# A change to a kernel

A Trainium2 kernel in raw Bass. Each change is traced through the code before it is run; then its result is given, and at the end why.

## The inputs

From the reference program:

~~~python
D_MODEL = 1024
BATCH = 1
SEQ = 128
DEPTH = 1
DEC_BATCH = 1
DEC_SEQ = 256
PAST_LEN = 128
GRID_W = 64
N_HEADS = 8
HEAD_DIM = 64
V_DIM = 2 * HEAD_DIM
AXIS_DIM = HEAD_DIM // 2
ROPE_THETA = 10000.0
N_FOURIER_GROUPS = 4
FOURIER_GROUP = D_MODEL // N_FOURIER_GROUPS
D_FF = 2816
N_EXPERTS = 8
TOP_K = 2
Q_BLOCK = 128
EPS = 1e-6
SUBLN_EPS = 1e-5
N_MOD = 6
LAMBDA_INIT_0 = 0.8 - 0.6 * math.exp(-0.3 * 0)
kernel_name = "hybrid_diffattn_fnet_prefix_diffusion_step"
F32 = jnp.float32
_drawn_inputs = setup_inputs
def setup_inputs(seed: int = 0) -> dict:
    key = jax.random.key(seed)
    ks = iter(jax.random.split(key, 40))
    nrm = lambda shape, s: jax.random.normal(next(ks), shape, F32) * s
    gain = lambda n: 1.0 + 0.02 * jax.random.normal(next(ks), (n,), F32)
    d = D_MODEL
    inv_d = d ** -0.5
    return {
        "x_prompt": nrm((BATCH, SEQ, d), 1.0),
        "x_sample": nrm((DEC_BATCH, DEC_SEQ, d), 1.0),
        "c": nrm((DEC_BATCH, d), 1.0),
        "cache_k_0": nrm((DEC_BATCH, PAST_LEN, N_HEADS, 2 * HEAD_DIM), 1.0),
        "cache_v_0": nrm((DEC_BATCH, PAST_LEN, N_HEADS, V_DIM), 1.0),
        "c_ctx": nrm((d,), 1.0),
        "ada_w_0": nrm((d, N_MOD * d), 0.5 * inv_d),
        "ada_b_0": nrm((N_MOD * d,), 0.02),
        "norm1_g_0": gain(d),
        "norm2_g_0": gain(d),
        "w_qkv_0": nrm((d, 3 * N_HEADS * 2 * HEAD_DIM), inv_d),
        "lambda_q1_0": nrm((HEAD_DIM,), 0.1),
        "lambda_k1_0": nrm((HEAD_DIM,), 0.1),
        "lambda_q2_0": nrm((HEAD_DIM,), 0.1),
        "lambda_k2_0": nrm((HEAD_DIM,), 0.1),
        "subln_g_0": gain(V_DIM),
        "w_o_0": nrm((N_HEADS * V_DIM, d), inv_d),
        "w_gu_0": nrm((d, 2 * D_FF), inv_d),
        "w_down_0": nrm((D_FF, d), D_FF ** -0.5),
        "ada_w_1": nrm((d, N_MOD * d), 0.5 * inv_d),
        "ada_b_1": nrm((N_MOD * d,), 0.02),
        "norm1_g_1": gain(d),
        "norm2_g_1": gain(d),
        "w_fourier_1": nrm((d, d), inv_d),
        "w_router_1": nrm((d, N_EXPERTS), inv_d),
        "w_gu_e_1": nrm((N_EXPERTS, d, 2 * D_FF), inv_d),
        "w_down_e_1": nrm((N_EXPERTS, D_FF, d), D_FF ** -0.5),
        "final_norm_g": gain(d),
    }
def setup_inputs(seed=0):
    import zlib
    import numpy as np
    out = dict(_drawn_inputs(seed))
    spreads = {}
    factors = {'norm1_g_0': 3.117,
     'norm2_g_0': 5.082,
     'lambda_k1_0': 3.571,
     'lambda_q2_0': 3.299,
     'lambda_k2_0': 4.447,
     'subln_g_0': 8.0,
     'norm1_g_1': 52.994,
     'norm2_g_1': 8.987,
     'final_norm_g': 9.599,
     'cache_k_0': 8.0,
     'cache_v_0': 8.0}
    for name, (base, spread) in spreads.items():
        noise = np.random.default_rng([zlib.crc32(name.encode()), seed]).standard_normal(out[name].shape)
        drawn = base * np.exp(spread * noise) if base else spread * noise
        out[name] = __import__('jax').numpy.asarray(drawn.astype(out[name].dtype))
    for name, factor in factors.items():
        out[name] = (out[name] * factor).astype(out[name].dtype)
    return out
~~~

## The kernel

This version passes the check below. Parts that the changes do not touch are left out, as marked.

~~~python
from contextlib import ExitStack
import numpy as np
import concourse.bass as bass
from concourse import mybir
F32 = mybir.dt.float32
F32R = mybir.dt.float32r
I32 = mybir.dt.int32
U32 = mybir.dt.uint32
ALU = mybir.AluOpType
ACT = mybir.ActivationFunctionType
AX = mybir.AxisListType
P = 128
D = 1024
# ... lines 14 to 19 stand in the diff
D_FF = 2816
N_EXP = 8
FFC = D_FF // 256
# ... lines 23 to 25 left out
SCALE = HD ** -0.5
HALF = 512
UNIT = 2048
RAW = 6
RING = 3
def ffn_units():
    out = []
    for c in range(FFC):
        out += [("gu", c, 0), ("gu", c, 1)]
        if c:
            out.append(("down", c - 1, 0))
# ... lines 37 to 61 stand in the diff
SPLIT_AT = [u for u, it in enumerate(STREAM) if it[0] != "ada"]
ADA_AT = [u for u, it in enumerate(STREAM) if it[0] == "ada"]
QKV0, WO0 = 0, len(QKV_UNITS)
FFN0 = WO0 + 4
WF0 = FFN0 + NU
# ... lines 67 to 70 left out
PER_PAIR = 2 * NU
# ... lines 72 to 78 left out
def build(nc, t):
    with ExitStack() as ctx:
        def sb(name, shape, dt=F32, stack=ctx):
            return stack.enter_context(nc.sbuf_tensor(name, shape, dt))
        def sem(name):
            return ctx.enter_context(nc.semaphore(name))
        ps = ctx.enter_context(nc.psum_tensor("ps", [P, 8, HALF], F32))
        raw = sb("raw", [P, RAW, UNIT])
# ... lines 87 to 93 stand in the diff
        tri = sb("tri", [P, P])
        ones = sb("ones", [P, 1])
# ... lines 96 to 100 left out
        modv = sb("modv", [P, 6, 2, KC, 2])
        mod_a = sb("mod_a", [P, 4, KC, 2])
# ... lines 103 to 153 left out
            return (sb("qT", [P, 2, TOK], F32, s), sb("kT", [P, 2, HALF], F32, s),
                    sb("prob", [P, 2, 2, TOK], F32, s), sb("amap", [P, 2, TOK], F32, s),
                    sb("aT", [P, 2, TOK], F32, s))
        h_hi, h_lo = over(phase_h)
        qT, kT, prob, amap, aT = over(phase_attn)
        def dense(s):
            sb("skip_h", [P, 2, KC, TOK], F32, s)
            h32 = sb("h32", [P, KC, TOK], F32, s)
# ... lines 162 to 171 left out
            with ExitStack() as q:
                ff_hi = sb("ff_hi", [P, 2, 2, TOK], F32R, q)
                ff_lo = sb("ff_lo", [P, 2, 2, TOK], F32R, q)
                tnh = sb("tnh", [P, 2, TOK], F32, q)
                hb = sb("hb", [P, 2, TOK], F32, q)
# ... lines 177 to 181 left out
        def one_or_other(s):
            with ExitStack() as q:
                xe = sb("xe", [P, 2, 2, KC, P], F32R, q)
            with ExitStack() as q:
                more = (sb("x_tok", [P, KC, P], F32, q), sb("x_hT", [P, 2, P], F32, q), sb("x_y", [P, D], F32, q))
# ... lines 187 to 199 left out
        qbuf = xn
        obuf = xn
        yacc = xn
        f_cos = xn
        final_g = mrow[:, 0:2, :].rearrange("p a n -> p (a n)")
        raw_loaded = [sem(f"raw_loaded{i}") for i in range(RAW)]
        hi_ready, lo_ready, unit_used, ada_used = map(sem, ("hi_ready", "lo_ready", "unit_used", "ada_used"))
# ... lines 207 to 219 stand in the diff
        o_sq, o_sum, o_ms, o_rs, on_ready = map(sem, ("o_sq", "o_sum", "o_ms", "o_rs", "on_ready"))
        gbc_ps, gbc_sb, proj_acc = map(sem, ("gbc_ps", "gbc_sb", "proj_acc"))
        tanh_ready, ffh_ready, ffhi_ready, fflo_ready, y_ps, y_added = map(
            sem, ("tanh_ready", "ffh_ready", "ffhi_ready", "fflo_ready", "y_ps", "y_added"))
        dft1_ps, dft1_act, dft1_dve, dft2_ps, ft_hi, ft_lo = map(
            sem, ("dft1_ps", "dft1_act", "dft1_dve", "dft2_ps", "ft_hi", "ft_lo"))
        logit_ps, logit_sb, r_neg, r_exp, mask_ready, pos_ps, pos_sb, gate_ready = map(
            sem, ("logit_ps", "logit_sb", "r_neg", "r_exp", "mask_ready", "pos_ps", "pos_sb", "gate_ready"))
        tokT_ps, tok_hi_ready, tok_lo_ready, zeroed = map(sem, ("tokT_ps", "tok_hi_ready", "tok_lo_ready", "zeroed"))
        cols_ready, sel_ready, selT_ps, selT_sb, rows_ps, rows_sb, xe_ps, xe_hi_ready, xe_lo_ready = map(
            sem, ("cols_ready", "sel_ready", "selT_ps", "selT_sb", "rows_ps", "rows_sb", "xe_ps", "xe_hi_ready",
# ... lines 231 to 262 left out
        def nth(i, j, c):
            return 2 * FFC * i + FFC * j + c
# ... lines 265 to 270 stand in the diff
                dst = slot_view(slot, kind)
                if kind == "ada":
# ... lines 273 to 284 left out
            for u, (kind, a, b) in enumerate(STREAM):
                if u >= RAW:
                    before = u - RAW
# ... lines 288 to 334 left out
        def wait_moe_loaded(eng, i, m):
            s = (MOE_U0 + m) % RAW
            more = moe_slot_total[s] * (m // PER_PAIR)
            eng.wait_ge(raw_loaded[s], moe_loaded[m % PER_PAIR] + more + moe_slot_total[s] * i)
        @block.gpsimd
        def _(pool):
            def load_bias(g):
# ... lines 342 to 348 stand in the diff
            load_bias(0)
            for r, name in enumerate(("lambda_q1_0", "lambda_k1_0", "lambda_q2_0", "lambda_k2_0")):
                pool.dma_start(lamv[:, r, :], t[name].partition_broadcast(P)).then_inc(lam_loaded, 16)
# ... lines 352 to 391 left out
            def norm_pool(n):
                for k in range(TILES):
                    pool.wait_ge(ssq_ready, 3 * n + k + 1)
                    pool.tensor_scalar(msq[:, n, k:k + 1], ssq[:, n, k:k + 1], 1.0 / D, EPS,
                                       ALU.mult, ALU.add).then_inc(msq_ready, 1)
                    pool.wait_ge(msq_ready, 3 * n + k + 1)
                    pool.tensor_tensor(rstd[:, n, k:k + 1], msq[:, n, k:k + 1], mhalf[:, 0:1],
                                       ALU.pow).then_inc(rstd_ready, 1)
# ... lines 400 to 410 stand in the diff
            pool.dma_start(iota[:], t["iota"]).then_inc(route_loaded, 16)
# ... lines 412 to 422 stand in the diff
                                   ALU.mult, ALU.add).then_inc(o_ms, 1)
                pool.wait_ge(o_ms, k + 1)
# ... lines 425 to 442 stand in the diff
            act.dma_start(ident[:], t["ident"]).then_inc(ident_loaded, 16)
            row = 0
            for name, n in (("c_ctx", 8), ("c", 8), ("norm1_g_0", 8), ("norm2_g_0", 8),
                            ("norm1_g_1", 8), ("norm2_g_1", 8), ("subln_g_0", 1)):
                src = t[name] if name != "c" else t[name].rearrange("b n -> (b n)")
                act.dma_start(vecs[row:row + n, :], src.rearrange("(k p) -> k p", p=P)).then_inc(vecs_loaded, 16)
# ... lines 449 to 451 left out
            def split_hi(s):
                u = SPLIT_AT[s]
                wait_loaded(act, u)
                if s >= RING:
                    act.wait_ge(unit_used, s - RING + 1)
                act.activation(ring_hi[:, s % RING, :], raw[:, u % RAW, :], ACT.Copy).then_inc(hi_ready, 1)
            def x_ready(n, k):
                if n == 0:
                    act.wait_ge(x_loaded, 32)
                else:
                    act.wait_ge(x_upd, 6 * n - 3 + k + 1)
            def norm_act(n, turned, split, gate_no):
                for k in range(TILES):
                    x_ready(n, k)
                    act.activation(xn[:, k, :], x[:, k, :], ACT.Square,
                                   accum_out=ssq[:, n, k:k + 1]).then_inc(ssq_ready, 1)
# ... lines 468 to 480 stand in the diff
                act.wait_ge(x_upd, 6 * q) if q else act.wait_ge(o_sb, 24)
                for j in range(4):
                    act.wait_ge(gbc_ps, 4 * q + j + 1)
# ... lines 484 to 486 left out
            act.activation(cond_t[:].rearrange("p c k -> p (c k)"), vecsT[:, 0:16], ACT.Tanh,
                           scale=0.5).then_inc(cond_tanh, 1)
# ... lines 489 to 495 stand in the diff
                if s + 2 < len(QKV_UNITS):
                    split_hi(QKV0 + s + 2)
# ... lines 498 to 512 left out
            def exps(i):
                n = P if i % 3 == 0 else TOK
                act.wait_ge(negmax, i + 1)
                if i >= 2:
                    act.wait_ge(a_ready, i - 1)
                for m in range(2):
                    ins = act.activation(prob[:, i % 2, m, 0:n], ps[:, 2 * (i % 2) + m, 0:n], ACT.Exp,
                                         bias=nmx[:, i % 2, m:m + 1], scale=SCALE,
                                         accum_out=sums[:, i % 2, m:m + 1])
                ins.then_inc(exp_done, 1)
            def map_turned(i):
                n = P if i % 3 == 0 else TOK
                act.wait_ge(aT_ps, i + 1)
                if i >= 2:
                    act.wait_ge(o_ps, i - 1)
# ... lines 528 to 556 stand in the diff
                    if c:
                        act.wait_ge(ffh_ready, 2 * c)
                    for j in range(2):
                        act.activation(tnh[:, j, :], ps[:, 2 * j, 0:TOK], ACT.Tanh, scale=0.5).then_inc(tanh_ready, 1)
                    if c >= 2:
                        act.wait_ge(unit_used, FFN0 + FFN_UNITS.index(("down", c - 2, 0)) + 1)
# ... lines 563 to 568 stand in the diff
                act.wait_ge(dft1_ps, n + 1)
# ... lines 570 to 577 stand in the diff
            for s in range(2):
                split_hi(WF0 + s + 2)
# ... lines 580 to 613 left out
            with act.Fori(0, PAIRS) as i:
# ... lines 615 to 620 left out
                for m in range(PER_PAIR + 1):
                    if m:
                        j, (kind, c, kh) = (m - 1) // NU, FFN_UNITS[(m - 1) % NU]
                        if kind == "gu" and kh == 1:
                            act.wait_ge(unit_used, MOE0 + m + PER_PAIR * i)
                            act.activation(et[:, par(j, c), :], ps[:, par(j, c), 0:256], ACT.Tanh,
                                           scale=0.5).then_inc(et_ready, 1)
# ... lines 628 to 679 left out
        def _(dve):
# ... lines 681 to 685 left out
            def split_lo(s):
                u = SPLIT_AT[s]
                dve.wait_ge(hi_ready, s + 1)
                dve.tensor_tensor(ring_lo[:, s % RING, :], raw[:, u % RAW, :],
                                  ring_hi[:, s % RING, :].bitcast(F32), ALU.subtract).then_inc(lo_ready, 1)
# ... lines 691 to 702 left out
            for r in range(2):
                dve.tensor_tensor_reduce(junk[:], lamv[:, 2 * r, :], lamv[:, 2 * r + 1, :], 1.0, 0.0,
                                         ALU.mult, ALU.add, lams[:, r:r + 1]).then_inc(lam_sum, 1)
                dve.wait_ge(lam_sum, r + 1)
            dve.wait_ge(lam_exp, 1)
            link(dve.tensor_scalar(lam[:], lams[:, 2:3], lams[:, 3:4], LAMBDA_INIT, ALU.subtract, ALU.add))
# ... lines 709 to 715 stand in the diff
                for c in range(2):
                    ins = dve.tensor_copy(
                        modv[:, g, :, :, c].rearrange("p v (h q) -> p (v h) q", h=2).rearrange("p j q -> p q j"),
                        src[:, :, :, c])
# ... lines 720 to 726 stand in the diff
                    dve.tensor_tensor(h_lo[:, :, k * P:(k + 1) * P], h32[:, :, k * P:(k + 1) * P],
                                      h_hi[:, :, k * P:(k + 1) * P].bitcast(F32), ALU.subtract).then_inc(hlo_ready, 1)
                return low
            def norm_dve(n, turned, split):
                gs, vs, gc, vc, row = NORMS[n]
                dve.wait_ge(modv_ready, max(gs, gc) + 1)
# ... lines 733 to 735 left out
                ins.then_inc(mod_a_ready, 1)
                dve.wait_ge(mod_a_ready, n + 1)
# ... lines 738 to 746 stand in the diff
                    if k:
                        low(k - 1)
                low(TILES - 1)
            norm_dve(0, 0, 0)
            def rope(n):
                buf = (qbuf, kbuf)[n // 2]
                for k in (1, 2):
# ... lines 754 to 761 left out
                    for f in range(2):
                        for a in range(2):
                            ins = dve.tensor_tensor(halves(g8(rope_b[:]))[:, :, a, f, :], halves(g8(xs))[:, :, a, 1 - f, :],
                                                    halves(table(sin))[:, :, a, f, :], ALU.mult)
# ... lines 766 to 789 stand in the diff
                link(dve.tensor_reduce(mx[:, i % 2, :], ps[:, 2 * (i % 2):2 * (i % 2) + 2, 0:n], AX.X, ALU.max))
                dve.tensor_scalar(nmx[:, i % 2, :], mx[:, i % 2, :], -SCALE, None, ALU.mult).then_inc(negmax, 1)
            def difference(i):
                n = P if i % 3 == 0 else TOK
                dve.wait_ge(exp_done, i + 1)
                link(dve.reciprocal(rs[:, i % 2, :], sums[:, i % 2, :]))
                link(dve.tensor_scalar(l1[:, i % 2:i % 2 + 1], rs[:, i % 2, 1:2], lam[:, 0:1], None, ALU.mult))
                link(dve.tensor_scalar(prob[:, i % 2, 1, 0:n], prob[:, i % 2, 1, 0:n], l1[:, i % 2:i % 2 + 1], None, ALU.mult))
                if i >= 2:
                    dve.wait_ge(aT_ps, i - 1)
                dve.scalar_tensor_tensor(amap[:, i % 2, 0:n], prob[:, i % 2, 0, 0:n], rs[:, i % 2, 0:1],
                                         prob[:, i % 2, 1, 0:n], ALU.mult, ALU.subtract).then_inc(a_ready, 1)
# ... lines 802 to 820 stand in the diff
                                  ALU.add).then_inc(o_sum, 1)
            for k in range(TILES):
                dve.wait_ge(o_rs, k + 1)
                dve.tensor_tensor(obuf[:, k, :].rearrange("p (h d) -> p h d", d=P),
                                  obuf[:, k, :].rearrange("p (h d) -> p h d", d=P),
                                  o_rstd[:, k, :].unsqueeze(2).to_broadcast([P, HEADS, P]),
                                  ALU.mult).then_inc(on_ready, 1)
            low = low_parts(1)
            for k in range(TILES):
                dve.wait_ge(xT_ps, 3 + k + 1)
                dve.wait_ge(o_sum, TILES)
                for q in range(2):
                    ins = dve.tensor_scalar(h32[:, 4 * q:4 * q + 4, k * P:(k + 1) * P],
# ... lines 834 to 841 stand in the diff
                for k in range(TILES):
                    if k < 2:
# ... lines 844 to 848 left out
                    cols = slice(n * HALF, (n + 1) * HALF)
                    link(dve.tensor_tensor(xn[:, k, cols], ps[:, n * 3 + k, :], gbc[:, COND[k], cols], ALU.mult))
                    dve.tensor_tensor(x[:, k, cols], x[:, k, cols], xn[:, k, cols], ALU.add).then_inc(x_upd, 1)
# ... lines 852 to 861 stand in the diff
                    dve.wait_ge(y_ps, 5 * c + n + 1)
                else:
                    dve.wait_ge(unit_used, FFN0 + FFN_UNITS.index(("down", c, 0)) + 1)
                dst = yacc[:, k, half * HALF:(half + 1) * HALF]
                if c == 0:
                    dve.tensor_copy(dst, ps[:, 4 + n % 3, :]).then_inc(y_added, 1)
# ... lines 868 to 882 stand in the diff
                        if c:
                            dve.wait_ge(fflo_ready, 2 * (c - 1) + j + 1)
                        link(dve.scalar_tensor_tensor(hb[:, j, :], tnh[:, j, :], 1.0, ps[:, 2 * j, 0:TOK],
# ... lines 886 to 904 stand in the diff
                for n in range(2):
                    for k in range(TILES):
                        cols = slice(n * HALF, (n + 1) * HALF)
                        link(dve.tensor_tensor(buf[:, k, cols], buf[:, k, cols], gbc[:, COND[k], cols], ALU.mult))
                        dve.tensor_tensor(x[:, k, cols], x[:, k, cols], buf[:, k, cols], ALU.add).then_inc(x_upd, 1)
# ... lines 910 to 977 left out
            for n in range(2 * TILES):
                dve.wait_ge(tok_hi_ready, n + 1)
                cols = slice((n % 2) * HALF, (n % 2 + 1) * HALF)
# ... lines 981 to 985 left out
            def combine(e, k):
                for half in range(2):
                    n = 2 * k + half
                    cols = slice(half * HALF, (half + 1) * HALF)
# ... lines 990 to 1037 left out
            with dve.If(blocks > 0):
                with dve.Fori(0, EXTRA) as b:
# ... lines 1040 to 1055 left out
                    for n in range(6):
                        k, half = n // 2, n % 2
                        cols = slice(half * HALF, (half + 1) * HALF)
# ... lines 1059 to 1071 left out
        def _(pe):
# ... lines 1073 to 1076 left out
            def ada_unit(g, k):
                n = KC * g + k
                u = ADA_AT[n]
                wait_loaded(pe, u)
                if k == 0 and g:
                    pe.wait_ge(modv_ready, g)
                for j in range(4):
                    ins = pe.matmul(ps[32 * j:32 * j + 32, 7, :], cond[:, k, :],
                                    raw[:, u % RAW, j * HALF:(j + 1) * HALF], start=(k == 0), stop=(k == KC - 1))
                ins.then_inc(ada_used, 1)
# ... lines 1087 to 1093 stand in the diff
            pe.transpose(ps[:, 6, 0:49], vecs[:], ident[0:49, 0:49]).then_inc(vecsT_ps, 1)
            pe.wait_ge(cond_ready, 1)
# ... lines 1096 to 1109 stand in the diff
                    for q in range(KC):
                        ins = pe.transpose(ps[:, 2 * k + q // 4, (q % 4) * P:(q % 4 + 1) * P],
                                           xn[:, k, q * P:(q + 1) * P], ident[:])
                    ins.then_inc(xT_ps, 1)
# ... lines 1114 to 1126 stand in the diff
                pe.wait_ge(lo_ready, first + s + 1)
                slot = (first + s) % RING
                for k in range(TILES):
                    if hsem is not None:
                        pe.wait_ge(hsem, hbase + k + 1)
                    for q in range(4):
                        kc = kh * 4 + q
                        cols = slice(k * P, (k + 1) * P)
# ... lines 1135 to 1139 left out
                ins.then_inc(unit_used, 1)
            for s, (_, n, kh) in enumerate(QKV_UNITS):
# ... lines 1142 to 1161 stand in the diff
                h, k = i // 3, i % 3
                pe.wait_ge(qT_sb, h + 1)
                pe.wait_ge(kT_sb, h + 1)
                if i >= 2:
                    pe.wait_ge(exp_done, i - 1)
                keys = slice(0, P) if k == 0 else slice(P, HALF)
                for m in range(2):
                    rows = slice(HD * m, HD * m + HD)
                    ins = pe.matmul(ps[:, 2 * (i % 2) + m, 0:(P if k == 0 else TOK)],
                                    qT[rows, h % 2, k * P:(k + 1) * P], kT[rows, h % 2, keys], start=True, stop=True)
                ins.then_inc(score_ps, 1)
            def turn_map(i):
                pe.wait_ge(a_ready, i + 1)
                if i:
                    pe.wait_ge(aT_sb, i)
                for b in range(1 if i % 3 == 0 else 3):
                    ins = pe.transpose(ps[:, 4, b * P:(b + 1) * P], amap[:, i % 2, b * P:(b + 1) * P], ident[:])
                ins.then_inc(aT_ps, 1)
            def values(i):
                h, k = i // 3, i % 3
                cols = slice(h * P, (h + 1) * P)
# ... lines 1183 to 1202 stand in the diff
            def projection(first, w, hsem, hbase):
                for s in range(4):
                    n, kh = s // 2, s % 2
                    project(first, n, kh, s, 3 * n, proj_acc, 4 * w + 2 * n, hsem if s == 0 else None, hbase)
            pe.wait_ge(h32_ready, 6)
# ... lines 1208 to 1210 left out
            pe.wait_ge(hlo_ready, 9)
            for s, (kind, c, kh) in enumerate(FFN_UNITS):
                pe.wait_ge(lo_ready, FFN0 + s + 1)
                slot = (FFN0 + s) % RING
                if kind == "gu":
                    if kh == 0 and c:
                        pe.wait_ge(ffh_ready, 2 * c)
                    for q in range(4):
                        for b in range(4):
                            w = q * HALF + (b % 2) * 256 + (b // 2) * P
                            cols = slice(w, w + P)
# ... lines 1222 to 1224 left out
                else:
# ... lines 1226 to 1228 left out
                    for n in range(6):
# ... lines 1230 to 1232 left out
                        for j in range(2):
                            cols = slice(k * P, (k + 1) * P)
                            w = slice(j * D + half * HALF, j * D + (half + 1) * HALF)
                            ins = mm3(ps[:, 4 + n % 3, :], ff_hi[:, c % 2, j, cols], ff_lo[:, c % 2, j, cols],
                                      ring_hi[:, slot, w], ring_lo[:, slot, w], j == 0, j == 1)
# ... lines 1238 to 1248 stand in the diff
                if n >= 6:
                    pe.wait_ge(dft1_act if n % 2 == 0 else dft1_dve, (n - 6) // 2 + 1)
# ... lines 1251 to 1256 left out
            for q in range(KC):
                cols = slice(q * P, (q + 1) * P)
# ... lines 1259 to 1267 left out
            pe.wait_ge(ft_lo, KC)
            projection(WF0, 1, None, 0)
# ... lines 1270 to 1275 stand in the diff
                for q in range(KC):
                    ins = pe.matmul(ps[:, 6, k * N_EXP:(k + 1) * N_EXP], h32[:, q, k * P:(k + 1) * P], wr[:, q, :],
# ... lines 1278 to 1441 left out
def shape_constants():
    f = np.float32
    rows = 256 // 64
    row = np.repeat(np.arange(rows), 64).astype(f)
# ... lines 1446 to 1450 left out
    def wave(n):
        a = 2 * np.pi * (np.outer(np.arange(n), np.arange(n)) % n) / n
        return np.cos(a), np.sin(a)
    c256, s256 = wave(256)
# ... lines 1455 to 1460 stand in the diff
        "rope_sin": (np.sin(ang) * sign).astype(f),
        "dft_ch": (np.concatenate([c256, s256], axis=1) / 16).astype(f),
# ... lines 1463 to 1480 left out
~~~

## The check

Each version is built for the chip and then run in the instruction-level simulator with its race detector on. The run must end, and the outputs must be finite and agree with the reference within bounds. A version can fail by a data race, a semaphore race, a deadlock, NaN or inf, wrong values, a read of memory that it has not written, or a refusal by the build. The simulator fills memory that was never written with NaN and refuses most reads of bytes that still belong to an earlier tile.

## Change 1, to the kernel above

~~~diff
--- before.py
+++ after.py
@@ -14,6 +14,7 @@
 KC = D // P
 TILES = 3
 TOK = TILES * P
+GATE_GROUPS = (1, 2, 4, 5)
 COND = (0, 1, 1)
 HEADS = 8
 HD = 64
@@ -37,25 +38,20 @@
     return out + [("down", FFC - 1, 0)]
 FFN_UNITS = ffn_units()
 NU = len(FFN_UNITS)
-def ada_slots(steps, groups, double):
-    todo = [(g, k) for g in groups for k in range(KC)]
-    out = []
-    for s in range(steps):
-        n = 2 if s < double else 1
-        out.append(todo[:n])
-        todo = todo[n:]
-    assert not todo
-    return out
 QKV_UNITS = [("qkv", n, kh) for n in range(6) for kh in range(2)]
-QKV_ADA = ada_slots(len(QKV_UNITS), (1, 2), 4)
-FFN_ADA = ada_slots(NU, (3, 4, 5), 0)
+ITEMS = HEADS * TILES
+def ada_at(item):
+    n = 2 * (item - 1)
+    return [(1 + m // KC, m % KC) for m in (n, n + 1)] if 0 <= n < 5 * KC else []
+def ada_complete(item):
+    before = ada_at(item - 1)
+    return before[1][0] if before and before[1][1] == KC - 1 else None
 def stream_before_experts():
     s = [("ada", 0, k) for k in range(KC)]
-    for u, more in zip(QKV_UNITS, QKV_ADA):
-        s += [u] + [("ada", g, k) for g, k in more]
+    s += QKV_UNITS
+    s += [("ada", g, k) for g in range(1, 6) for k in range(KC)]
     s += [("wo", n, kh) for n in range(2) for kh in range(2)]
-    for u, more in zip(FFN_UNITS, FFN_ADA):
-        s += [(u[0], u[1], u[2])] + [("ada", g, k) for g, k in more]
+    s += FFN_UNITS
     s += [("wf", n, kh) for n in range(2) for kh in range(2)]
     return s
 STREAM = stream_before_experts()
@@ -87,7 +83,9 @@
         ring_hi = sb("ring_hi", [P, RING, UNIT], F32R)
         ring_lo = sb("ring_lo", [P, RING, UNIT], F32R)
         x = sb("x", [P, TILES, D])
-        mrow = sb("mrow", [P, 3, HALF])
+        mrow = sb("mrow", [P, 2, HALF])
+        gates = sb("gates", [P, HALF])
+        lane = sb("lane", [P, 6])
         gbc = sb("gbc", [P, 2, D])
         ident = sb("ident", [P, P])
         iota = sb("iota", [P, P])
@@ -207,13 +205,14 @@
         x_loaded, vecs_loaded, ident_loaded, lam_loaded = map(sem, ("x_loaded", "vecs_loaded", "ident_loaded", "lam_loaded"))
         rope_loaded, cache_loaded, dft_loaded, route_loaded, final_g_loaded = map(
             sem, ("rope_loaded", "cache_loaded", "dft_loaded", "route_loaded", "final_g_loaded"))
+        lane_loaded, gates_ready = map(sem, ("lane_loaded", "gates_ready"))
         bias_loaded = [sem(f"bias_loaded{g}") for g in range(6)]
         const_ready, vecsT_ps, vecsT_sb, cond_tanh, cond_ready, vch, lam_exp, lam_sum = map(
             sem, ("const_ready", "vecsT_ps", "vecsT_sb", "cond_tanh", "cond_ready", "vch", "lam_exp", "lam_sum"))
         mrow_ready, modT_ps, modv_ready, mod_a_ready = map(
             sem, ("mrow_ready", "modT_ps", "modv_ready", "mod_a_ready"))
-        ssq_ready, msq_ready, rstd_ready, xn_ready, xT_ps, h32_ready, hhi_ready, hlo_ready, x_upd = map(
-            sem, ("ssq_ready", "msq_ready", "rstd_ready", "xn_ready", "xT_ps", "h32_ready", "hhi_ready", "hlo_ready", "x_upd"))
+        ssq_ready, msq_ready, rstd_ready, xn_ready, xT_ps, h32_ready, h32_upper, hhi_ready, hlo_ready, x_upd = map(
+            sem, ("ssq_ready", "msq_ready", "rstd_ready", "xn_ready", "xT_ps", "h32_ready", "h32_upper", "hhi_ready", "hlo_ready", "x_upd"))
         qkv_acc, qkv_sb, rope_done, ctx_stored = map(sem, ("qkv_acc", "qkv_sb", "rope_done", "ctx_stored"))
         qkT_ps, qT_sb, kT_sb, score_ps, negmax, exp_done, a_ready, aT_ps, aT_sb, o_ps, o_sb = map(
             sem, ("qkT_ps", "qT_sb", "kT_sb", "score_ps", "negmax", "exp_done", "a_ready", "aT_ps", "aT_sb", "o_ps", "o_sb"))
@@ -265,6 +264,7 @@
         def down_used(i, j, c):
             jj, cc = (j, c - 2) if c >= 2 else (j - 1, c - 2 + FFC)
             return MOE0 + NU * jj + FFN_UNITS.index(("down", cc, 0)) + 1 + PER_PAIR * i
+        NORMS = ((0, 0, 0, 1, 16), (1, 1, 2, 0, 24), (3, 0, 3, 1, 32), (4, 1, 5, 0, 40))
         @block.sync
         def _(sp):
             def load(slot, kind, a, b, source=None, loaded=raw_loaded):
@@ -342,7 +342,7 @@
                 b = t[f"ada_b_{g // 3}"]
                 for j in range(4):
                     src = b[(g % 3) * UNIT + j * HALF:(g % 3) * UNIT + (j + 1) * HALF]
-                    pool.dma_start(mrow[32 * j:32 * j + 32, g % 3, :],
+                    pool.dma_start(mrow[32 * j:32 * j + 32, g % 2, :],
                                    src.partition_broadcast(32)).then_inc(bias_loaded[g], 16)
             pool.memset(mhalf[:], -0.5).then_inc(const_ready, 1)
             pool.memset(ones[:], 1.0).then_inc(const_ready, 1)
@@ -400,11 +400,11 @@
             pool.wait_ge(const_ready, 2)
             norm_pool(0)
             load_bias(1)
-            load_bias(2)
             for c, name in enumerate(("rope_cos", "rope_sin")):
                 pool.dma_start((cos, sin)[c][:], t[name].rearrange("(t p) n -> p t n", p=P)).then_inc(rope_loaded, 16)
             for c, name in enumerate(("cache_k_0", "cache_v_0")):
                 pool.dma_start(gbc[:, c, :], t[name].rearrange("b p h d -> (b p) (h d)")).then_inc(cache_loaded, 16)
+            pool.dma_start(lane[:], t["lane"]).then_inc(lane_loaded, 16)
             pool.dma_start(dft_ch[:], t["dft_ch"].rearrange("(k p) n -> p k n", p=P)).then_inc(dft_loaded, 16)
             pool.dma_start(dft_p[:], t["dft_p"].rearrange("p (k n) -> p k n", k=2)).then_inc(dft_loaded, 16)
             pool.dma_start(dft_s[:], t["dft_s"].rearrange("(k p) (c n) -> p k c n", p=P, c=2)).then_inc(dft_loaded, 16)
@@ -412,11 +412,14 @@
             pool.dma_start(tri[:], t["tri"]).then_inc(route_loaded, 16)
             pool.dma_start(wr[:], t["w_router_1"].rearrange("(k p) n -> p k n", p=P)).then_inc(route_loaded, 16)
             pool.wait_ge(modv_ready, 1)
-            load_bias(3)
+            load_bias(2)
             pool.wait_ge(qkv_sb, 3 * 3 + 1)
             pool.dma_start(t["k_ctx"], kbuf[:, 0, :]).then_inc(ctx_stored, 16)
             pool.wait_ge(qkv_sb, 3 * 5 + 1)
             pool.dma_start(t["v_ctx"], v[:, 0, :]).then_inc(ctx_stored, 16)
+            for g in range(3, 6):
+                pool.wait_ge(modv_ready, g - 1)
+                load_bias(g)
             for k in range(TILES):
                 pool.wait_ge(o_sum, k + 1)
                 pool.tensor_scalar(o_msq[:, k, :], o_ssq[:, k, :], 1.0 / P, SUBLN_EPS,
@@ -425,18 +428,14 @@
                 pool.tensor_tensor(o_rstd[:, k, :], o_msq[:, k, :], mhalf[:, 0:HEADS],
                                    ALU.pow).then_inc(o_rs, 1)
             norm_pool(1)
-            pool.wait_ge(gbc_ps, 4)
-            load_bias(4)
-            pool.wait_ge(gbc_ps, 8)
-            load_bias(5)
+            pool.wait_ge(modv_ready, 6)
+            pool.dma_start(final_g, t["final_norm_g"].partition_broadcast(P)).then_inc(final_g_loaded, 16)
             norm_pool(2)
             norm_pool(3)
             pool.wait_ge(tokT_ps, 2 * TILES)
             for buf in (acc[:], y_hi[:].bitcast(F32), y_lo[:].bitcast(F32), selT[:, 1, :].bitcast(F32), gate_col[:]):
                 pool.memset(buf, 0.0).then_inc(zeroed, 1)
             further_blocks()
-            pool.wait_ge(gbc_ps, 16)
-            pool.dma_start(final_g, t["final_norm_g"].partition_broadcast(P)).then_inc(final_g_loaded, 16)
             norm_pool(4)
         @block.scalar
         def _(act):
@@ -468,13 +467,27 @@
                 for k in range(TILES):
                     act.wait_ge(rstd_ready, 3 * n + k + 1)
                     act.activation(xn[:, k, :], x[:, k, :], ACT.Copy, scale=rstd[:, n, k:k + 1]).then_inc(xn_ready, 1)
+                modulate(n, turned)
                 if gate_no is not None:
                     spread_gate(gate_no)
                 if split is not None:
-                    high_parts(turned, split)
-            def high_parts(turned, split):
+                    high_parts(turned, split, n)
+            def modulate(n, turned):
+                gs, vs = NORMS[n][0:2]
+                act.wait_ge(mod_a_ready, n + 1)
+                for k in range(TILES):
+                    act.wait_ge(xT_ps, 3 * turned + k + 1)
+                    for q in range(4, KC):
+                        ins = act.activation(h32[:, q, k * P:(k + 1) * P],
+                                             ps[:, 2 * k + 1, (q - 4) * P:(q - 3) * P], ACT.Identity,
+                                             scale=mod_a[:, n, q, COND[k]:COND[k] + 1],
+                                             bias=modv[:, gs, vs, q, COND[k]:COND[k] + 1])
+                    ins.then_inc(h32_upper, 1)
+            def high_parts(turned, split, norm_no):
                 for k in range(TILES):
                     act.wait_ge(h32_ready, 3 * turned + k + 1)
+                    if norm_no is not None:
+                        act.wait_ge(h32_upper, 3 * norm_no + k + 1)
                     act.activation(h_hi[:, :, k * P:(k + 1) * P], h32[:, :, k * P:(k + 1) * P],
                                    ACT.Copy).then_inc(hhi_ready, 1)
             def spread_gate(q):
@@ -489,7 +502,7 @@
             act.wait_ge(lam_sum, 2)
             act.activation(lams[:, 2:4], lams[:, 0:2], ACT.Exp).then_inc(lam_exp, 1)
             norm_act(0, 0, None, None)
-            high_parts(0, 0)
+            high_parts(0, 0, 0)
             split_hi(QKV0)
             split_hi(QKV0 + 1)
             for s in range(len(QKV_UNITS) + 1):
@@ -528,29 +541,26 @@
                 act.activation(aT[:, i % 2, 0:n], ps[:, 4, 0:n], ACT.Copy).then_inc(aT_sb, 1)
             keys_turned(0)
             exps(0)
-            for i in range(24):
+            for i in range(ITEMS + 1):
+                if 1 <= i:
+                    map_turned(i - 1)
+                if i + 1 < ITEMS:
+                    exps(i + 1)
                 if i % 3 == 1 and i // 3 + 1 < HEADS:
                     keys_turned(i // 3 + 1)
-                if i + 1 < 24:
-                    exps(i + 1)
-                map_turned(i)
+                if ITEMS - 2 <= i < ITEMS:
+                    split_hi(WO0 + i - (ITEMS - 2))
             act.wait_ge(ctx_stored, 32)
             for k in range(TILES):
                 act.wait_ge(o_sb, 24)
                 act.activation(kbuf[:, k, :], obuf[:, k, :], ACT.Square).then_inc(o_sq, 1)
-            split_hi(WO0)
-            split_hi(WO0 + 1)
             spread_gate(0)
-            high_parts(1, 1)
-            for s in range(2):
-                split_hi(WO0 + s + 2)
+            high_parts(1, 1, None)
+            for s in range(WO0 + 2, FFN0 + 2):
+                split_hi(s)
             norm_act(1, 2, None, 1)
-            high_parts(2, 2)
-            split_hi(FFN0)
-            split_hi(FFN0 + 1)
+            high_parts(2, 2, 1)
             for s in range(NU + 1):
-                if s + 2 < NU:
-                    split_hi(FFN0 + s + 2)
                 if s and FFN_UNITS[s - 1][0] == "gu" and FFN_UNITS[s - 1][2] == 1:
                     c = FFN_UNITS[s - 1][1]
                     act.wait_ge(unit_used, FFN0 + s)
@@ -563,6 +573,10 @@
                     for j in range(2):
                         act.wait_ge(ffh_ready, 2 * c + j + 1)
                         act.activation(ff_hi[:, c % 2, j, :], hb[:, j, :], ACT.Copy).then_inc(ffhi_ready, 1)
+                if s + 2 < NU:
+                    split_hi(FFN0 + s + 2)
+            split_hi(WF0)
+            split_hi(WF0 + 1)
             norm_act(2, 3, None, 2)
             for n in range(0, 12, 2):
                 k, g = n // 4, n % 4
@@ -570,8 +584,6 @@
                 act.wait_ge(xT_ps, 3 * 3 + 3)
                 act.activation(f_cos[:, k, g * 256:(g + 1) * 256], ps[:, n % 6, 0:256], ACT.Copy)
                 act.activation(f_sin[:, k, g * 256:(g + 1) * 256], ps[:, n % 6, 256:512], ACT.Copy).then_inc(dft1_act, 1)
-            split_hi(WF0)
-            split_hi(WF0 + 1)
             for k in range(KC):
                 act.wait_ge(dft2_ps, k + 1)
                 act.activation(h_hi[:, k, :], ps[:, k % 6, 0:TOK], ACT.Copy).then_inc(ft_hi, 1)
@@ -709,7 +721,18 @@
             def ada_rows_out(g):
                 dve.wait_ge(ada_used, KC * (g + 1))
                 dve.wait_ge(bias_loaded[g], 64)
-                dve.tensor_tensor(mrow[:, g % 3, :], ps[:, 7, :], mrow[:, g % 3, :], ALU.add).then_inc(mrow_ready, 1)
+                dve.tensor_tensor(mrow[:, g % 2, :], ps[:, 7, :], mrow[:, g % 2, :], ALU.add).then_inc(mrow_ready, 1)
+                if g in GATE_GROUPS:
+                    n = GATE_GROUPS.index(g)
+                    dve.wait_ge(mrow_ready, g + 1)
+                    if n == 0:
+                        dve.wait_ge(lane_loaded, 16)
+                        ins = dve.tensor_scalar(gates[:], mrow[:, g % 2, :], lane[:, g:g + 1], None, ALU.mult)
+                    else:
+                        dve.wait_ge(gates_ready, n)
+                        ins = dve.scalar_tensor_tensor(gates[:], mrow[:, g % 2, :], lane[:, g:g + 1], gates[:],
+                                                       ALU.mult, ALU.add)
+                    ins.then_inc(gates_ready, 1)
             def ada_cols_out(g):
                 dve.wait_ge(modT_ps, g + 1)
                 src = ps[:, 7, :].rearrange("p (q j r) -> p q j r", q=4, j=4)
@@ -720,7 +743,6 @@
                 ins.then_inc(modv_ready, 1)
             ada_rows_out(0)
             ada_cols_out(0)
-            NORMS = ((0, 0, 0, 1, 16), (1, 1, 2, 0, 24), (3, 0, 3, 1, 32), (4, 1, 5, 0, 40))
             def low_parts(split):
                 def low(k):
                     dve.wait_ge(hhi_ready, 3 * split + k + 1)
@@ -738,9 +760,9 @@
                 low = low_parts(split) if split is not None else (lambda k: None)
                 for k in range(TILES):
                     dve.wait_ge(xT_ps, 3 * turned + k + 1)
-                    for q in range(KC):
+                    for q in range(4):
                         ins = dve.tensor_scalar(h32[:, q, k * P:(k + 1) * P],
-                                                ps[:, 2 * k + q // 4, (q % 4) * P:(q % 4 + 1) * P],
+                                                ps[:, 2 * k, q * P:(q + 1) * P],
                                                 mod_a[:, n, q, COND[k]:COND[k] + 1],
                                                 modv[:, gs, vs, q, COND[k]:COND[k] + 1], ALU.mult, ALU.add)
                     ins.then_inc(h32_ready, 1)
@@ -766,24 +788,18 @@
                     link(ins)
                     dve.tensor_tensor(xs, rope_a[:], rope_b[:], ALU.add).then_inc(rope_done, 1)
                     dve.wait_ge(rope_done, 2 * n + k)
-            def ada_events(plan, step):
-                return [g for s, more in enumerate(plan) if s == step for g, k in more if k == KC - 1]
             split_lo(QKV0)
             split_lo(QKV0 + 1)
             for s in range(len(QKV_UNITS) + 2):
-                for g in ada_events(QKV_ADA, s - 2):
-                    ada_cols_out(g)
                 if s + 2 < len(QKV_UNITS):
                     split_lo(QKV0 + s + 2)
                 if 2 <= s < 10 and s % 2 == 0:
                     rope(s // 2 - 1)
-                for g in ada_events(QKV_ADA, s - 1):
-                    ada_rows_out(g)
             def queries_turned(h):
                 dve.wait_ge(qkT_ps, h + 1)
                 if h >= 2:
                     dve.wait_ge(score_ps, 3 * (h - 1))
-                dve.tensor_copy(qT[:, h % 2, :], ps[:, 7, 0:TOK]).then_inc(qT_sb, 1)
+                dve.tensor_copy(qT[:, h % 2, :], ps[:, 5, 0:TOK]).then_inc(qT_sb, 1)
             def row_max(i):
                 n = P if i % 3 == 0 else TOK
                 dve.wait_ge(score_ps, i + 1)
@@ -802,19 +818,25 @@
             def out_rows(i):
                 h, k = i // 3, i % 3
                 dve.wait_ge(o_ps, i + 1)
-                dve.tensor_copy(obuf[:, k, h * P:(h + 1) * P], ps[:, 5, k * P:(k + 1) * P]).then_inc(o_sb, 1)
+                dve.tensor_copy(obuf[:, k, h * P:(h + 1) * P], ps[:, 5, TOK:HALF]).then_inc(o_sb, 1)
             queries_turned(0)
             row_max(0)
-            for i in range(24):
+            for i in range(ITEMS + 3):
+                if i < ITEMS:
+                    difference(i)
+                if i >= 3:
+                    out_rows(i - 3)
+                if i + 1 < ITEMS:
+                    row_max(i + 1)
+                group = ada_complete(i)
+                if group is not None:
+                    ada_rows_out(group)
                 if i % 3 == 1 and i // 3 + 1 < HEADS:
                     queries_turned(i // 3 + 1)
-                if i + 1 < 24:
-                    row_max(i + 1)
-                difference(i)
-                if i:
-                    out_rows(i - 1)
-            out_rows(23)
-            split_lo_wo = [WO0, WO0 + 1]
+                if group is not None:
+                    ada_cols_out(group)
+                if ITEMS - 2 <= i < ITEMS:
+                    split_lo(WO0 + i - (ITEMS - 2))
             for k in range(TILES):
                 dve.wait_ge(o_sq, k + 1)
                 dve.tensor_reduce(o_ssq[:, k, :], kbuf[:, k, :].rearrange("p (h d) -> p h d", d=P), AX.X,
@@ -834,8 +856,6 @@
                                             ps[:, 2 * k + q, :].rearrange("p (q n) -> p q n", q=4),
                                             sub_g[:, 0:1], None, ALU.mult)
                 ins.then_inc(h32_ready, 1)
-            for s in split_lo_wo:
-                split_lo(s)
             for k in range(TILES):
                 low(k)
             def add_projection(w, n, first):
@@ -852,10 +872,15 @@
             split_lo(WO0 + 2)
             split_lo(WO0 + 3)
             add_projection(0, 0, WO0)
+            split_lo(FFN0)
+            split_lo(FFN0 + 1)
             add_projection(0, 1, WO0)
             norm_dve(1, 2, 2)
-            split_lo(FFN0)
-            split_lo(FFN0 + 1)
+            def low_hidden(c):
+                for j in range(2):
+                    dve.wait_ge(ffhi_ready, 2 * c + j + 1)
+                    dve.tensor_tensor(ff_lo[:, c % 2, j, :], hb[:, j, :], ff_hi[:, c % 2, j, :].bitcast(F32),
+                                      ALU.subtract).then_inc(fflo_ready, 1)
             def add_y(c, n):
                 k, half = n // 2, n % 2
                 if n < 5:
@@ -868,15 +893,9 @@
                 else:
                     dve.wait_ge(y_added, 6 * (c - 1) + n + 1)
                     dve.tensor_tensor(dst, ps[:, 4 + n % 3, :], dst, ALU.add).then_inc(y_added, 1)
-            for s in range(NU + 2):
-                for g in ada_events(FFN_ADA, s - 2):
-                    ada_cols_out(g)
-                if s + 2 < NU:
-                    split_lo(FFN0 + s + 2)
-                prev = FFN_UNITS[s - 1] if 1 <= s <= NU else None
-                down = s < NU and FFN_UNITS[s][0] == "down"
-                silu = prev is not None and prev[0] == "gu" and prev[2] == 1
-                if silu:
+            for s in range(NU + 1):
+                prev = FFN_UNITS[s - 1] if s else None
+                if prev is not None and prev[0] == "gu" and prev[2] == 1:
                     c = prev[1]
                     for j in range(2):
                         dve.wait_ge(tanh_ready, 2 * c + j + 1)
@@ -886,19 +905,16 @@
                                                       ALU.add, ALU.mult))
                         dve.scalar_tensor_tensor(hb[:, j, :], hb[:, j, :], 0.5, ps[:, 2 * j + 1, 0:TOK],
                                                  ALU.mult, ALU.mult).then_inc(ffh_ready, 1)
-                if down:
-                    for n in range(3):
-                        add_y(FFN_UNITS[s][1], n)
-                if silu:
-                    for j in range(2):
-                        dve.wait_ge(ffhi_ready, 2 * c + j + 1)
-                        dve.tensor_tensor(ff_lo[:, c % 2, j, :], hb[:, j, :], ff_hi[:, c % 2, j, :].bitcast(F32),
-                                          ALU.subtract).then_inc(fflo_ready, 1)
-                if down:
-                    for n in range(3, 6):
-                        add_y(FFN_UNITS[s][1], n)
-                for g in ada_events(FFN_ADA, s - 1):
-                    ada_rows_out(g)
+                    for n in range(6 if c else 0):
+                        if n == 3:
+                            low_hidden(c)
+                        add_y(c - 1, n)
+                    if c == 0:
+                        low_hidden(c)
+                if s + 2 < NU:
+                    split_lo(FFN0 + s + 2)
+            for n in range(6):
+                add_y(FFC - 1, n)
             dve.wait_ge(y_added, 6 * FFC)
             dve.wait_ge(gbc_sb, 8)
             def add_gated(buf):
@@ -1087,7 +1103,7 @@
             def ada_turn(g):
                 pe.wait_ge(mrow_ready, g + 1)
                 for q in range(4):
-                    ins = pe.transpose(ps[:, 7, q * P:(q + 1) * P], mrow[:, g % 3, q * P:(q + 1) * P], ident[:])
+                    ins = pe.transpose(ps[:, 7, q * P:(q + 1) * P], mrow[:, g % 2, q * P:(q + 1) * P], ident[:])
                 ins.then_inc(modT_ps, 1)
             pe.wait_ge(ident_loaded, 16)
             pe.wait_ge(vecs_loaded, 7 * 16)
@@ -1096,14 +1112,6 @@
             for k in range(KC):
                 ada_unit(0, k)
             ada_turn(0)
-            def ada_step(plan, s):
-                if 1 <= s <= len(plan):
-                    for g, k in plan[s - 1]:
-                        if k == KC - 1:
-                            ada_turn(g)
-                if s < len(plan):
-                    for g, k in plan[s]:
-                        ada_unit(g, k)
             def turn_rows(ordinal, ready, base):
                 for k in range(TILES):
                     pe.wait_ge(ready, base + k + 1)
@@ -1114,13 +1122,13 @@
             def spread_gate(q):
                 layer, second = q // 2, q % 2
                 g = 3 * layer + 1 + second
-                pe.wait_ge(mrow_ready, g + 1)
+                pe.wait_ge(gates_ready, GATE_GROUPS.index(g) + 1)
                 for n in range(4):
                     if n or q:
                         pe.wait_ge(gbc_sb, 4 * q + n)
                     c, half = n // 2, n % 2
-                    row = 32 * (2 * second + half) + c
-                    pe.matmul(ps[:, 6, :], ident[:, row:row + 1].to_broadcast([P, P]), mrow[:, g % 3, :],
+                    row = 32 * (2 * second + half) + 2 * g + c
+                    pe.matmul(ps[:, 6, :], ident[:, row:row + 1].to_broadcast([P, P]), gates[:],
                               start=True, stop=True).then_inc(gbc_ps, 1)
             turn_rows(0, xn_ready, 0)
             def project(first, n, kh, s, banks, acc_sem, acc_base, hsem, hbase):
@@ -1142,20 +1150,19 @@
                 if kh == 0 and n >= 2:
                     pe.wait_ge(qkv_sb, 3 * (n - 1))
                 project(QKV0, n, kh, s, (n % 2) * 3, qkv_acc, 2 * n, hlo_ready if s == 0 else None, 0)
-                ada_step(QKV_ADA, s)
-            ada_step(QKV_ADA, len(QKV_UNITS))
             def turn_heads(h):
                 if h:
                     pe.wait_ge(qT_sb, h)
                     pe.wait_ge(kT_sb, h)
                 else:
-                    pe.wait_ge(modv_ready, 3)
                     pe.wait_ge(qkv_sb, 18)
                     pe.wait_ge(rope_done, 8)
                     pe.wait_ge(cache_loaded, 32)
+                if h > 1:
+                    pe.wait_ge(o_sb, 3 * h - 4)
                 cols = slice(h * P, (h + 1) * P)
                 for k in range(TILES):
-                    pe.transpose(ps[:, 7, k * P:(k + 1) * P], qbuf[:, k, cols], ident[:])
+                    pe.transpose(ps[:, 5, k * P:(k + 1) * P], qbuf[:, k, cols], ident[:])
                     pe.transpose(ps[:, 6, k * P:(k + 1) * P], kbuf[:, k, cols], ident[:])
                 pe.transpose(ps[:, 6, TOK:HALF], gbc[:, 0, cols], ident[:]).then_inc(qkT_ps, 1)
             def scores(i):
@@ -1183,20 +1190,28 @@
                 pe.wait_ge(aT_sb, i + 1)
                 if i:
                     pe.wait_ge(o_sb, i)
+                if i < ITEMS - 3:
+                    pe.wait_ge(qT_sb, (i + 1) // 3 + 1)
                 vs = [v[:, 0, cols]] if k == 0 else [v[:, 1, cols], v[:, 2, cols], gbc[:, 1, cols]]
                 for b, vb in enumerate(vs):
-                    ins = pe.matmul(ps[:, 5, k * P:(k + 1) * P], aT[:, i % 2, b * P:(b + 1) * P], vb,
+                    ins = pe.matmul(ps[:, 5, TOK:HALF], aT[:, i % 2, b * P:(b + 1) * P], vb,
                                     start=(b == 0), stop=(b == len(vs) - 1))
                 ins.then_inc(o_ps, 1)
             turn_heads(0)
             scores(0)
-            for i in range(24):
+            for i in range(ITEMS + 2):
+                if i + 1 < ITEMS:
+                    scores(i + 1)
+                if 1 <= i <= ITEMS:
+                    turn_map(i - 1)
+                if ada_complete(i) is not None:
+                    ada_turn(ada_complete(i))
                 if i % 3 == 1 and i // 3 + 1 < HEADS:
                     turn_heads(i // 3 + 1)
-                if i + 1 < 24:
-                    scores(i + 1)
-                turn_map(i)
-                values(i)
+                for g, k in ada_at(i):
+                    ada_unit(g, k)
+                if i >= 2:
+                    values(i - 2)
             pe.wait_ge(o_sb, 24)
             turn_rows(1, on_ready, 0)
             spread_gate(0)
@@ -1238,11 +1253,10 @@
                         if n < 5:
                             ins.then_inc(y_ps, 1)
                 ins.then_inc(unit_used, 1)
-                ada_step(FFN_ADA, s)
-            ada_step(FFN_ADA, NU)
             turn_rows(3, xn_ready, 6)
             spread_gate(2)
             pe.wait_ge(h32_ready, 12)
+            pe.wait_ge(h32_upper, 9)
             pe.wait_ge(dft_loaded, 48)
             for n in range(12):
                 k, g = n // 4, n % 4
@@ -1270,6 +1284,7 @@
             turn_rows(4, xn_ready, 9)
             spread_gate(3)
             pe.wait_ge(h32_ready, 15)
+            pe.wait_ge(h32_upper, 12)
             pe.wait_ge(gbc_sb, 16)
             pe.wait_ge(route_loaded, 48)
             for k in range(TILES):
@@ -1455,6 +1470,7 @@
     c128, s128 = wave(128)
     return {
         "ident": np.eye(128, dtype=f),
+        "lane": (np.arange(128)[:, None] % 32 // 2 == np.arange(6)[None, :]).astype(f),
         "iota": np.tile(np.arange(128, dtype=f), (128, 1)),
         "tri": np.triu(np.ones((128, 128), f), 1),
         "rope_cos": np.cos(ang).astype(f),
~~~

### Trace

1. Hunks, in order:
- `GATE_GROUPS`; `ITEMS` = 24, `ada_at`, `ada_complete`. STREAM becomes 8 ada, 12 qkv, 40 ada, 4 wo, FFN, 4 wf.
- `mrow` shrinks to 2 slots; new `gates`, `lane`; new semaphores `lane_loaded`, `gates_ready`, `h32_upper`; NORMS moves up.
- Pool: bias goes to slot `g % 2` behind `modv_ready`; `lane` DMA; `final_g` behind `modv_ready` 6.
- ACT: `modulate` reads bank 2k+1 into h32 rows 4..7; attention and FFN loops reordered; `split_hi` moved.
- DVE: builds `gates`; norm reads bank 2k only; qT comes from `ps[:, 5, 0:TOK]`, out rows from `ps[:, 5, TOK:HALF]`; loops reordered.
- PE: `spread_gate` reads `gates`; q transposes go to bank 5, `values` to `ps[:, 5, TOK:HALF]`; new `o_sb`, `qT_sb`, `h32_upper` waits; the `modv_ready` 3 wait is removed.
- Constant `lane`.

2. Ada schedule. `ada_at(1)` = (1,0),(1,1); `ada_at(4)` = (1,6),(1,7); `ada_at(20)` = (5,6),(5,7); `ada_at(21)` has n = 40 and is empty. Groups complete at trips 5, 9, 13, 17, 21. Is there a cycle at trip 5? PE runs scores(6), turn_map(4), then `ada_turn(1)`, which needs `mrow_ready` 2. DVE trip 5 runs difference(5) (exps(5) from ACT trip 4), out_rows(2) (values(2), PE trip 4), row_max(6), then `ada_rows_out(1)` with `ada_used` 16 met at trip 4. `ada_unit(2,0)` needs `modv_ready` 2, raised by `ada_cols_out(1)` in the same DVE trip. Trip 13 adds turn_heads(5), which needs `o_sb` 11, given by out_rows(10) early in DVE trip 13. Every wait is met.

3. `mrow` slots. load_bias(2) writes slot 0 after `modv_ready` 1, which follows `modT_ps` 1, the end of ada_turn(0). load_bias(3) writes slot 1 after `modv_ready` 2. The `gates` read of slot 1 stands before `ada_cols_out(1)` on VectorE's strict FIFO, with a `modT_ps` wait between. `final_g` covers both slots after `modv_ready` 6, and `spread_gate` now reads `gates` instead. `gates` is first written at n = 0 and chained by `gates_ready`; the last update (trip 21) precedes `on_ready`, which turn_rows(1) waits on before spread_gate(0). Row `2 * g + c` needs `cond` to repeat the two conditions over 32 columns; the lines filling `cond` are left out.

4. `modulate`. ACT waits `mod_a_ready` n+1 and `xT_ps`, and reads bank 2k+1 while DVE reads bank 2k: separate banks. Identity with `[P,1]` scale and bias and a PSUM source is an allowed ScalarE form. `h32_upper` reaches 3, 6, 9, 12 for norms 0..3. `high_parts(2, 2, 1)` waits 4..6; PE waits 9 and 12: the counts agree. Bank reuse: `project` starts tile k behind `hlo_ready` k+1, which follows `hhi_ready` k+1, which follows `h32_upper` k+1. The call for the final norm is left out.

5. Attention, liveness and other buffers. scores(3) (PE trip 2) needs `qT_sb` 2 and `kT_sb` 2, raised in trip 1 after `qkT_ps` 2. map_turned(2) (ACT trip 3) needs `o_ps` 1, from values(0) at PE trip 2. values(1) needs `o_sb` 1, from DVE trip 3, after difference(3), whose exps(3) ran in ACT trip 2. Last trips: map_turned(23) at ACT 24, values(23) at PE 25, out_rows(23) at DVE 26. `nmx` slot (i+1)%2 is rewritten after difference(i) waited `exp_done` i+1. Bank 4 stays behind `aT_sb`. The removed `modv_ready` 3 guarded bank 7, which q has left; bank 5 is freed by `qkv_sb` 18.

6. Bank 5, q transposes against out_rows. turn_heads(h) runs at PE trip 3h−2; the last values issued before it is values(3h−5). `pe.wait_ge(o_sb, 3 * h - 4)` means out_rows(3h−5) is done. For h = 2: values(1), `o_sb` 2. That direction is guarded.

7. Bank 5, values against queries_turned. `queries_turned(h)` reads `ps[:, 5, 0:TOK]` and raises `qT_sb` to h+1. values(j) writes `ps[:, 5, TOK:HALF]` behind `pe.wait_ge(qT_sb, (i + 1) // 3 + 1)`. Is the read finished before the next write into that bank?
- h = 1: turn_heads(1) at trip 1; the next values is values(0) at trip 2, after scores(3) waited `qT_sb` 2. Ordered.
- h = 2: PE trip 4 runs scores(5), turn_map(3), turn_heads(2), ada units (1,6),(1,7), then values(2). values(2) waits `aT_sb` 3, `o_sb` 2 and `qT_sb` 3 // 3 + 1 = 2. `qT_sb` 2 was reached in DVE trip 1; queries_turned(2) would give 3. `o_sb` 2 comes from out_rows(1), which stands before queries_turned(2) in DVE trip 4. `aT_sb` 3 comes from ACT trip 3. The two ada units have k ≠ 0 and wait only on their loads. In the other direction, queries_turned(2) waits `qkT_ps` 3 and `score_ps` 3, neither raised by values(2).
- h = 3: trip 7, values(5) waits `qT_sb` 3 and needs 4. Trips 10, 16 and 19 fall short by one in the same way. Only trip 13 is saved, by `ada_unit(4,0)` waiting `modv_ready` 4.

So a TensorE write and a VectorE read of bank 5, over all 128 partitions, have no semaphore between them. The Trainium skill, "PSUM — Partial Sum Buffer", states that two engines on one bank and quadrant collide even at disjoint columns, and that guarding must go by bank, not by address. The columns 0:384 and 384:512 are disjoint, so this is a bank conflict and not a byte overlap.

8. Moved splits. split_hi(12) at ACT trip 22 needs stream unit 60, whose raw slot held ada unit 54, consumed at PE trip 18. split_hi(FFN0+1) waits `unit_used` 15 (third wo unit), whose low part DVE issues before add_projection(0,0). Nothing blocks there.

9. FFN loop. Unit s = down(c−1) follows gu(c,1); its `split_lo` ran at trip s−2. DVE trip s does silu(c), add_y 0..2, low_hidden(c), add_y 3..5. `ffhi_ready` comes from ACT trip s before its split_hi, behind down(c−2), which is long finished. `y_added` ends at 66 = 6·FFC after `add_y(FFC - 1, n)`. `fflo_ready` 2(c−1)+j+1 was raised one silu earlier. No cycle appears in the printed lines.

10. Weighing. No deadlock shows in the printed waits. The missing order in step 7 holds on every schedule and first arises at attention trip 4, between values(2) and queries_turned(2). The open points (the layout of `cond`, the final norm call) rest on lines left out, and a wrong gate value would show only at the end. The two ada units between turn_heads(2) and values(2) may separate the accesses in time, but they add no ordering. The forecast is that the race detector reports a PSUM bank conflict on bank 5.

Verdict before the run: it fails with a data race (chance of passing: 14 in 100).

### Result

The version failed with a data race.

~~~text
PsumBankConflict: PSUM bank conflict (core 0): DVE READ(ps) and the earlier PE WRITE(ps) both use PSUM bank 5, partitions 0-31, and nothing orders them: the earlier instruction is PE instruction #573 and engine DVE is only synchronized with PE instructions through #562.
Prior Instruction I-6043 :  PE Matmult out=[dt.float32@ps_set+2944:[[4096, 128], [1, 128]]] in=[dt.float32@gbc_set+1024:[[2048, 128], [1, 128]], dt.float32@aT_set+256:[[768, 128], [1, 128]]] start_tensor_calc=False stop_tensor_calc=True tile_size=(128, 128) tile_position=(0, 0)  update:S[o_ps]++1
Current Instruction I-3577 : DVE TensorCopy wait:S[score_ps]>=3 out=[dt.float32@qT_set:[[768, 128], [1, 384]]] in=[dt.float32@ps_set+2560:[[4096, 128], [1, 384]]]  update:S[qT_sb]++1
~~~

## Trying a fix

Step 7 found this fault. The message's earlier PE write, #573 with update o_ps, is the last matmul of values(2) into bank 5. The current VectorE read, waiting score_ps>=3 and writing qT, is queries_turned(2). PE instruction #562 lies before that write. The qT_sb wait needs one more, ending with values(19).

~~~diff
--- before.py
+++ after.py
@@ -1191,6 +1191,6 @@
                 if i:
                     pe.wait_ge(o_sb, i)
-                if i < ITEMS - 3:
-                    pe.wait_ge(qT_sb, (i + 1) // 3 + 1)
+                if i < ITEMS - 4:
+                    pe.wait_ge(qT_sb, (i + 1) // 3 + 2)
                 vs = [v[:, 0, cols]] if k == 0 else [v[:, 1, cols], v[:, 2, cols], gbc[:, 1, cols]]
                 for b, vb in enumerate(vs):
~~~

values(i) now waits for the copy of the newest turned head: values(2) for 3, values(5) for 4, values(19) for 8, the final count. queries_turned(2) needs only scores(5) and turn_heads(2), issued before values(2), and values(1), so no cycle appears; trip 13 also holds. turn_heads keeps its o_sb wait. The remaining risk is a hidden second fault, or a wrong gate row if the left-out cond layout differs. Chance of passing: 80 in 100.

The patched version passed the check.

The patched version passed in the simulator and was not run on a chip. The patch cures the fault: `(i + 1) // 3 + 2` puts each `values` write after the copy of the newest head turned before it. It gives up that overlap in bank 5, and also the overlap of `values(2)` with `row_max(5)`, which VectorE runs before the copy; the raised waits at trips 7, 10, 16 and 19 do the same. The forecast's "needs only" is too narrow: VectorE's trip 4 runs `difference(4)` first, which waits `exp_done` 5 from ScalarE and `aT_ps` 3.

## Why change 1 failed

Two engines on one PSUM bank and quadrant must be ordered even at disjoint columns, as the page that step 7 cites states. Before the change q sat in bank 7 and the `values` output in bank 5, so the two never met.

A chip is harmed too if the accesses overlap in time: that page reports a collision error and wrong read data, here in `qT` (not run on a chip).

The trace in hindsight. Step 7 decided it, and holds. Step 3 (layout of `cond`) and step 4 (final norm call) flagged left-out lines; step 5's "bank 5 is freed by `qkv_sb` 18" also rested on unprinted evacuation lines without saying so. The patched version differs from the failing one only in the `qT_sb` wait, so the pass settles these doubts and the liveness counts for the simulator. The same shortfall at trips 7, 10, 16 and 19 was not reported by any run; the patch raises those waits too. The trace named no second fault, and the run showed none.

To carry over. When a change packs two regions into one PSUM bank, or moves an instruction that uses a shared bank to another loop trip, recompute the wait values from the trip at which each instruction is now issued, against every read or write of the same bank and quadrant by another engine. Disjoint columns give no protection.
